# A change to a kernel

A Trainium2 kernel in Tile for eight cores. Each change is traced through the code before it is run; then its result is given, and at the end why.

## The inputs

From the reference program:

~~~python
D_MODEL = 1024
BATCH = 1
SEQ = 1024
DEPTH = 2
GRID_W = 64
ATTN_Q_HEADS = 8
ATTN_KV_HEADS = 2
ATTN_HEAD_DIM = 64
ATTN_WIDTH = ATTN_Q_HEADS * ATTN_HEAD_DIM
ATTN_KV_WIDTH = ATTN_KV_HEADS * ATTN_HEAD_DIM
Q_BLOCK = 128
RET_HEADS = 4
RET_HEAD_DIM = 128
RET_WIDTH = RET_HEADS * RET_HEAD_DIM
RET_CHUNK = 128
N_BRANCHES = 2
ROPE_THETA = 10000.0
EPS = 1e-6
IN_SPLITS = (ATTN_WIDTH, ATTN_KV_WIDTH, ATTN_KV_WIDTH, ATTN_WIDTH,
             RET_WIDTH, RET_WIDTH, RET_WIDTH, RET_WIDTH, N_BRANCHES * D_MODEL)
D_IN = sum(IN_SPLITS)
kernel_name = "hybrid_gqa_retention_gated_encoder"
_drawn_inputs = setup_float32
def setup_float32(seed: int = 0) -> dict:
    key = jax.random.key(0)
    ks = jax.random.split(key, 14)
    f32 = jnp.float32
    x = jax.random.normal(ks[0], (BATCH, SEQ, D_MODEL), f32)
    norm_g = 1.0 + 0.02 * jax.random.normal(ks[1], (DEPTH, D_MODEL), f32)
    w_in = jax.random.normal(ks[2], (DEPTH, D_MODEL, D_IN), f32) * D_MODEL ** -0.5
    attn_q_norm = 1.0 + 0.02 * jax.random.normal(ks[3], (DEPTH, ATTN_HEAD_DIM), f32)
    attn_k_norm = 1.0 + 0.02 * jax.random.normal(ks[4], (DEPTH, ATTN_HEAD_DIM), f32)
    base_logit = jnp.log(2.0 ** (5.0 + jnp.arange(RET_HEADS, dtype=f32)) - 1.0)
    ret_decay_fwd = base_logit[None] + 0.1 * jax.random.normal(ks[5], (DEPTH, RET_HEADS), f32)
    ret_decay_bwd = base_logit[None] + 0.1 * jax.random.normal(ks[6], (DEPTH, RET_HEADS), f32)
    ret_gn_w = 1.0 + 0.02 * jax.random.normal(ks[7], (DEPTH, RET_WIDTH), f32)
    w_branch_attn = jax.random.normal(ks[8], (DEPTH, ATTN_WIDTH, D_MODEL), f32) * ATTN_WIDTH ** -0.5
    w_branch_ret = jax.random.normal(ks[9], (DEPTH, RET_WIDTH, D_MODEL), f32) * RET_WIDTH ** -0.5
    w_out = jax.random.normal(ks[10], (DEPTH, D_MODEL, D_MODEL), f32) * D_MODEL ** -0.5
    final_norm_g = 1.0 + 0.02 * jax.random.normal(ks[11], (D_MODEL,), f32)
    return {"x": x, "norm_g": norm_g, "w_in": w_in, "attn_q_norm": attn_q_norm,
            "attn_k_norm": attn_k_norm, "ret_decay_fwd": ret_decay_fwd,
            "ret_decay_bwd": ret_decay_bwd, "ret_gn_w": ret_gn_w,
            "w_branch_attn": w_branch_attn, "w_branch_ret": w_branch_ret,
            "w_out": w_out, "final_norm_g": final_norm_g}
def setup_float32(seed=0):
    import zlib
    import numpy as np
    out = dict(_drawn_inputs(seed))
    spreads = {}
    factors = {'norm_g': 2.789,
     'attn_q_norm': 8.0,
     'attn_k_norm': 8.0,
     'ret_gn_w': 6.353,
     'final_norm_g': 2.831}
    for name, (base, spread) in spreads.items():
        noise = np.random.default_rng([zlib.crc32(name.encode()), seed]).standard_normal(out[name].shape)
        drawn = base * np.exp(spread * noise) if base else spread * noise
        out[name] = __import__('jax').numpy.asarray(drawn.astype(out[name].dtype))
    for name, factor in factors.items():
        out[name] = (out[name] * factor).astype(out[name].dtype)
    return out
def setup_inputs():
    return {k: jnp.asarray(v).astype(jnp.bfloat16) for k, v in setup_float32(0).items()}
~~~

## The kernel

This version passes the check below.

~~~python
import numpy as np
from concourse import mybir, bass
from concourse.masks import make_identity
from concourse.libnrt import PhysicalAddress, logical_to_physical_core_id
F32 = mybir.dt.float32
F16 = mybir.dt.float16
BF16 = mybir.dt.bfloat16
ALU = mybir.AluOpType
ACT = mybir.ActivationFunctionType
AX = mybir.AxisListType
P = 128
NR = 8
EPS = 1e-6
GROUP = [list(range(NR))]
QA, KA, VA, GA, QR, KR, VR, GR, GM = 0, 512, 640, 768, 1280, 1792, 2304, 2816, 3328
OFF_K, OFF_V, OFF_KR, OFF_VR, PAY = 0, 256, 388, 900, 1412
def input_shard_spec():
    return {"x": (None, ("core_a", "core_b"), None)}
def rope_tables():
    s = np.arange(1024)
    row, col = (s // 64).astype(np.float64), (s % 64).astype(np.float64)
    parts = []
    for hd in (64, 128):
        da = hd // 2
        inv = 10000.0 ** (-np.arange(0, da, 2) / da)
        ang = np.stack([row[:, None] * inv, col[:, None] * inv], axis=1)
        c, sn = np.cos(ang), np.sin(ang)
        parts.append(np.stack([c, c], axis=2).reshape(1024, hd))
        parts.append(np.stack([-sn, sn], axis=2).reshape(1024, hd))
    return np.concatenate(parts, axis=1).astype(np.float16)
def kernel(tc, ins, outs):
    nc = tc.nc
    V, S, G, T = nc.vector, nc.scalar, nc.gpsimd, nc.tensor
    pid = nc.sync.partition_id()
    par = pid % 2
    rope_d = nc.inline_tensor(rope_tables(), name="rope_tab")
    rank_d = nc.inline_tensor((np.arange(NR, dtype=np.float32) * P).reshape(NR, 1), name="rank_tab")
    w_in, w_ba, w_br, w_o = ins["w_in"], ins["w_branch_attn"], ins["w_branch_ret"], ins["w_out"]
    dma_log = []
    def ld(out, in_):
        d = nc.sync.dma_start(out=out, in_=in_)
        if len(dma_log) >= 2:
            tc.add_manual_dep(d.ins, dma_log[-2].ins.name,
                              mybir.DependencyInfo(mybir.DependencyClass.Sync, mybir.DependencyReason.DATA),
                              reason="bounded loads in flight")
        dma_log.append(d)
    with (
        tc.sbuf_pool(name="const", bufs=1) as cp,
        tc.sbuf_pool(name="wts", bufs=8) as wp,
        tc.sbuf_pool(name="work", bufs=1) as sp,
        tc.sbuf_pool(name="tmp", bufs=2) as tp,
        tc.psum_pool(name="psa", bufs=2) as pa,
        tc.psum_pool(name="psb", bufs=1) as pb,
        tc.psum_pool(name="psf", bufs=2) as pf,
        tc.psum_pool(name="pso", bufs=1) as po_,
    ):
        def t1k(shape, name):
            return tp.tile(shape, F16, name=name, tag="t1k", bufs=16)
        def t2k(shape, dt, name):
            return tp.tile(shape, dt, name=name, tag="t2k", bufs=4)
        xb = [sp.tile([P, 1024], BF16, name=f"xb{m}", tag=("tgL", "tgs")[m]) for m in range(2)]
        nc.sync.dma_start(out=xb[0][:], in_=ins["x"][0, bass.ds(par * P, P), :])
        nc.sync.dma_start(out=xb[1][:], in_=ins["x"][0, bass.ds((1 - par) * P, P), :])
        def wload(src, cols, tag="w"):
            width = sum(n for _, n in cols)
            t = wp.tile([P, 8, width], BF16, name="wt", tag=tag, bufs=2 if tag == "wkv" else 8)
            v = src.rearrange("(k p) c -> p k c", p=P)
            o = 0
            for c, n in cols:
                ld(t[:, :, o:o + n], v[:, :, bass.ds(c, n)])
                o += n
            return t
        def load_layer(l):
            d = {}
            wi = w_in[l]
            d["kv"] = wload(wi, [(KA + par * 64, 64), (VA + par * 64, 64)], "wkv")
            d["q"] = wload(wi, [(QR + par * 256, 256), (QA + par * 256, 256)])
            if l == 0:
                small_loads()
            d["kr"] = wload(wi, [(KR + par * 256, 256), (VR + par * 256, 256)])
            if l == 0:
                nc.sync.dma_start(out=gnw[:], in_=ins["ret_gn_w"].rearrange("l d -> (l d)").partition_broadcast(P))
            d["gg"] = wload(wi, [(GA + par * 256, 256), (GR + par * 256, 256)])
            for b in range(2):
                d[f"gm{b}"] = wload(wi, [(GM + b * 1024 + par * 512, 512)])
            for nm, src in (("wbr", w_br[l]), ("wba", w_ba[l])):
                t = wp.tile([P, 2, 4, 512], BF16, name="wt", tag="w")
                v = src.rearrange("(k p) c -> p k c", p=P)
                for j, c in ((0, par * 512), (1, (1 - par) * 512)):
                    ld(t[:, j], v[:, :, bass.ds(c, 512)])
                d[nm] = t
            for j, c in ((0, par * 512), (1, (1 - par) * 512)):
                t = wp.tile([P, 4, 1024], BF16, name="wt", tag="w")
                ld(t[:], w_o[l][bass.ds(c, 512), :].rearrange("(k p) c -> p k c", p=P))
                d[f"wo{j}"] = t
            if l == 0:
                nc.sync.dma_start(out=fng[:], in_=ins["final_norm_g"][:].partition_broadcast(P))
            return d
        rope = cp.tile([P, 2, 384], F16, name="rope")
        rk = cp.tile([P, 1], F32, name="rk")
        gn_rows = cp.tile([16, P], BF16, name="gn_rows")
        qkw = cp.tile([P, 2, 2, 64], BF16, name="qkw")
        dec = cp.tile([P, 2, 8], BF16, name="dec")
        gnw = cp.tile([P, 2, 512], BF16, name="gnw")
        fng = cp.tile([P, 1024], BF16, name="fng")
        nc.scalar.dma_start(out=gn_rows[:], in_=ins["norm_g"].rearrange("l (k p) -> (l k) p", p=P))
        nc.scalar.dma_start(out=dec[:, 0, :], in_=ins["ret_decay_fwd"].rearrange("l h -> (l h)").partition_broadcast(P))
        nc.scalar.dma_start(out=dec[:, 1, :], in_=ins["ret_decay_bwd"].rearrange("l h -> (l h)").partition_broadcast(P))
        def small_loads():
            nc.scalar.dma_start(out=qkw[:, 0], in_=ins["attn_q_norm"].rearrange("l d -> (l d)").partition_broadcast(P))
            nc.scalar.dma_start(out=qkw[:, 1], in_=ins["attn_k_norm"].rearrange("l d -> (l d)").partition_broadcast(P))
            nc.sync.dma_start(out=rk[:], in_=rank_d[bass.ds(pid, 1), :].to_broadcast([P, 1]))
            nc.sync.dma_start(out=rope[:, 0], in_=rope_d[bass.ds(pid * P, P), :])
            nc.sync.dma_start(out=rope[:, 1], in_=rope_d[bass.ds((pid // 2) * 256 + (1 - par) * P, P), :])
        wl = load_layer(0)
        ident32 = cp.tile([P, P], F32, name="ident32")
        ident = cp.tile([P, P], F16, name="ident")
        identb = cp.tile([16, 16], BF16, name="identb")
        make_identity(nc, ident32[:])
        V.tensor_copy(out=ident[:], in_=ident32[:])
        V.tensor_copy(out=identb[:], in_=ident32[0:16, 0:16])
        mhalf = cp.tile([P, 8], F32, name="mhalf")
        V.memset(mhalf[:], -0.5)
        iot = sp.tile([P, 8, P], F32, name="iot", tag="AT", bufs=2)
        G.iota(iot[:], pattern=[[-P, 8], [1, P]], base=0, channel_multiplier=-1, allow_small_or_imprecise_dtypes=True)
        gps = pb.tile([P, 16], BF16, name="psb")
        T.transpose(gps[:], gn_rows[:], identb[:])
        gT = cp.tile([P, 16], F32, name="gT")
        V.tensor_copy(out=gT[:], in_=gps[:])
        lg = cp.tile([P, 16], F32, name="lg")
        l1 = cp.tile([P, 16], F32, name="l1")
        nlg = cp.tile([P, 16], F32, name="nlg")
        dflat = dec[:].rearrange("p a b -> p (a b)")
        V.tensor_scalar(l1[:], dflat, -1.0, None, ALU.mult)
        V.tensor_tensor(l1[:], l1[:], dflat, ALU.min)
        S.activation(l1[:], l1[:], ACT.Exp)
        S.activation(l1[:], l1[:], ACT.Ln, bias=1.0)
        V.tensor_scalar(lg[:], dflat, 0.0, None, ALU.min)
        V.tensor_tensor(lg[:], lg[:], l1[:], ALU.subtract)
        V.tensor_scalar(nlg[:], lg[:], -1.0, None, ALU.mult)
        kscale = cp.tile([P, 1], F32, name="kscale")
        V.memset(kscale[:], float(np.log(P ** -0.5)))
        atab = cp.tile([P, 2, 2, 2, 2, 64], F16, name="atab")
        def make_atab(l):
            for t in range(2):
                sc = 0.125 if t == 0 else 1.0
                w = qkw[:, t, l, :]
                wv = w.rearrange("p (a f j) -> p a f j", a=2, f=2)
                for m in range(2):
                    V.scalar_tensor_tensor(atab[:, l, t, m, 0, :], rope[:, m, 0:64], sc, w, ALU.mult, ALU.mult)
                    sv = rope[:, m, 64:128].rearrange("p (a f j) -> p a f j", a=2, f=2)
                    ov = atab[:, l, t, m, 1, :].rearrange("p (a f j) -> p a f j", a=2, f=2)
                    for f in range(2):
                        V.scalar_tensor_tensor(ov[:, :, f, :], sv[:, :, f, :], sc, wv[:, :, 1 - f, :], ALU.mult, ALU.mult)
        gnh = cp.tile([P, 2, 512], F16, name="gnh")
        dpos = cp.tile([P, 8, P], F16, name="dpos")
        dneg = cp.tile([P, 8, P], F16, name="dneg")
        dm = [cp.tile([P, 2, 4, 2, 2, P], F16, name=f"dm{l}") for l in range(2)]
        def make_masks(l):
            for h in range(4):
                i = l * 4 + h
                s, hh = h // 2, h % 2
                ef = t2k([P, 8, P], F16, "ef")
                eb = t2k([P, 8, P], F16, "eb")
                S.activation(ef[:], dpos[:], ACT.Exp, scale=lg[:, i:i + 1], bias=kscale[:, 0:1])
                S.activation(eb[:], dneg[:], ACT.Exp, scale=nlg[:, 8 + i:9 + i], bias=kscale[:, 0:1])
                for m in range(2):
                    b = m ^ s
                    V.tensor_tensor(dm[l][:, s, :, m, hh, :], ef[:, b::2, :], eb[:, b::2, :], ALU.min)
        pay = [cp.tile([P, PAY], F16, name=f"pay{l}") for l in range(2)]
        every = cp.tile([P, NR, PAY], F16, name="every")
        qT = cp.tile([65, 8, P], F16, name="qT")
        qrT = cp.tile([P, 4, P], F16, name="qrT")
        ug = cp.tile([P, 2, 512], F16, name="ug")
        tgR = cp.tile([P, 2, 512], F16, name="tgR")
        hTr = cp.tile([P, 8, P], F16, name="hTr")
        nmz = cp.tile([P, 8, 65], F16, name="nmz")
        G.memset(nmz[:], 0.0)
        for l in range(2):
            G.memset(pay[l][:, OFF_K:OFF_K + 256], 0.0)
            G.memset(pay[l][64:65, OFF_K:OFF_K + 256], 1.0)
            G.memset(pay[l][:, OFF_V:OFF_V + 132], 2.0)
        def rstd_of(ss, n, inv):
            ms = tp.tile([P, 8], F32, name="ms", bufs=4)
            r = tp.tile([P, 8], F32, name="rs", bufs=4)
            V.tensor_scalar(ms[:, 0:n], ss, inv, EPS, ALU.mult, ALU.add)
            G.tensor_tensor(r[:, 0:n], ms[:, 0:n], mhalf[:, 0:n], ALU.pow)
            return r
        def rope_rot(dst, t, tabc, tabs, nh, hd):
            a = t1k([P, 512], "ra")
            b = t1k([P, 512], "rb")
            n = nh * hd
            q = hd // 4
            av = a[:, 0:n].rearrange("p (h d) -> p h d", h=nh)
            tv = t.rearrange("p (h d) -> p h d", h=nh)
            V.tensor_tensor(av, tv, tabc.unsqueeze(1).to_broadcast([P, nh, hd]), ALU.mult)
            t5 = t.rearrange("p (h a f j) -> p h a f j", h=nh, a=2, f=2)
            b5 = b[:, 0:n].rearrange("p (h a f j) -> p h a f j", h=nh, a=2, f=2)
            s4 = tabs.rearrange("p (a f j) -> p a f j", a=2, f=2)
            for f in range(2):
                V.tensor_tensor(
                    b5[:, :, :, f, :], t5[:, :, :, 1 - f, :],
                    s4[:, :, f, :].unsqueeze(1).to_broadcast([P, nh, 2, q]), ALU.mult)
            V.tensor_tensor(dst, a[:, 0:n], b[:, 0:n], ALU.add)
        def qk_rstd(z, nh):
            n = nh * 64
            sq = t2k([P, 512], F32, "sq")
            S.activation(sq[:, 0:n].rearrange("p (h d) -> p h d", h=nh), z, ACT.Square)
            ss = tp.tile([P, 8], F32, name="ss", bufs=4)
            V.tensor_reduce(ss[:, 0:nh], sq[:, 0:n].rearrange("p (h d) -> p h d", h=nh), AX.X, ALU.add)
            return rstd_of(ss[:, 0:nh], nh, 1.0 / 64)
        def sumsq(src, ss_col, eng):
            junk = t2k([P, 1024], F16, "junk")
            n = src.shape[-1]
            if eng == "act":
                S.activation(junk[:, 0:n], src, ACT.Square, accum_out=ss_col)
            else:
                V.tensor_tensor_reduce(junk[:, 0:n], src, src, 1.0, 0.0, ALU.mult, ALU.add, ss_col)
        def norm_T(src, r, l, dst):
            xs = t2k([P, 1024], F16, "xs")
            pt = pb.tile([P, 8, P], F16, name="psb")
            for hf in range(2):
                sl = slice(hf * 512, hf * 512 + 512)
                V.tensor_scalar(xs[:, sl], src[:, sl], r[:, 0:1], None, ALU.mult)
                for k in range(hf * 4, hf * 4 + 4):
                    T.transpose(pt[:, k, :], xs[:, k * P:(k + 1) * P], ident[:])
            V.tensor_tensor(dst[:, 0:4], pt[:, 0:4], gT[:, l * 8:l * 8 + 4].unsqueeze(2).to_broadcast([P, 4, P]), ALU.mult)
            for k in range(4, 8):
                S.activation(dst[:, k], pt[:, k], ACT.Copy, scale=gT[:, l * 8 + k:l * 8 + k + 1])
        def each_arm():
            for arm in tc.SwitchCoreId([mybir.EngineType.Pool], n=256):
                lg_ = arm.logical
                r = lg_ % 8
                pd = logical_to_physical_core_id(lg_ - r + (r ^ 1), arm.node_id_4, trn_type="TRN2")
                yield r % 2, arm.pa, PhysicalAddress.from_phys(pd)
        def fused_pair(cc, sem, moves):
            for p_, me, peer in each_arm():
                ts = []
                for k, (dst, src0, src1) in enumerate(moves):
                    n = 8 // len(moves)
                    m0 = ((1 << n) - 1) << (k * n)
                    ts.append(bass.RemoteDMATransfer(
                        dma_engine_mask=m0, src=src0, dst=bass.Dst(dst(p_), rid=me.rid, pnc=me.pnc, write_sem=sem.sem)))
                    ts.append(bass.RemoteDMATransfer(
                        dma_engine_mask=m0 << 8, src=src1, dst=bass.Dst(dst(p_), rid=peer.rid, pnc=peer.pnc, write_sem=sem.sem)))
                cc.remote_dma_fused(ts)
        def to_peer(cc, sem, dst, src):
            for p_, me, peer in each_arm():
                cc.remote_dma(dst, src, remote_sem=sem, pid=peer.pnc, routing_id=peer.rid, dma_engine_mask=0xffff)
        x = cp.tile([P, 1024], F32, name="x")
        ssx = cp.tile([P, 2, 2], F32, name="ssx")
        for l in range(2):
            w = wl
            shared = [every[:], qT[:], qrT[:], ug[:], tgR[:], hTr[:]]
            with tc.collective(replica_groups=GROUP, shared_outs=shared, sems=6) as cc:
                hTo = sp.tile([P, 8, P], F16, name="hTo")
                hTp = hTr
                if l == 0:
                    hTp = sp.tile([P, 8, P], F16, name="hTp", tag="goT")
                    for m, eng in ((0, "act"), (1, "dve")):
                        ss = tp.tile([P, 8], F32, name="ss", bufs=4)
                        sumsq(xb[m][:], ss[:, 0:1], eng)
                        norm_T(xb[m], rstd_of(ss[:, 0:1], 1, 1.0 / 1024), l, (hTo, hTp)[m])
                    make_atab(0)
                    G.tensor_copy(out=x[:], in_=xb[0][:])
                    V.tensor_scalar(dpos[:], iot[:], rk[:, 0:1], 0.0, ALU.add, ALU.max)
                    V.tensor_scalar(dneg[:], iot[:], rk[:, 0:1], 0.0, ALU.add, ALU.min)
                else:
                    ss = tp.tile([P, 8], F32, name="ss", bufs=4)
                    V.tensor_tensor(ss[:, 0:1], ssx[:, 0, 0:1], ssx[:, 0, 1:2], ALU.add)
                    norm_T(x, rstd_of(ss[:, 0:1], 1, 1.0 / 1024), l, hTo)
                    to_peer(cc, cc.sems[4], hTr[:], hTo[:])
                    cc.wait_inc(cc.sems[4], 16, acquire=[hTr[:]])
                hTs = (hTo, hTp)
                def zmm(nm, m, c0, n, ps):
                    for k in range(8):
                        T.matmul(ps, lhsT=hTs[m][:, k, :], rhs=w[nm][:, k, c0:c0 + n], start=(k == 0), stop=(k == 7))
                py = pay[l]
                qsT = sp.tile([64, 2, 4, P], F16, name="qsT")
                qsR = sp.tile([P, 2, 2, P], F16, name="qsR")
                ugs = sp.tile([P, 2, 512], F16, name="ugs", tag="mT")
                qro, qrr, kr_ = [None] * 2, [None] * 2, [None] * 2
                def k_z(m, ps):
                    zmm("kv", m, 0, 128, ps[:, m * 128:(m + 1) * 128])
                def k_chain(ps):
                    zk = t1k([P, 2, 128], "zk")
                    S.copy(zk[:], ps[:, 0:256].rearrange("p (m c) -> p m c", m=2))
                    kn = t1k([P, 2, 64], "kn")
                    for m in range(2):
                        rope_rot(kn[:, m], zk[:, m, 0:64], atab[:, l, 1, m, 0, :], atab[:, l, 1, m, 1, :], 1, 64)
                    rs = qk_rstd(zk[:, :, 0:64], 2)
                    kro = t1k([P, 2, 64], "kro")
                    V.tensor_tensor(kro[:], kn[:], rs[:, 0:2].unsqueeze(2).to_broadcast([P, 2, 64]), ALU.mult)
                    G.tensor_copy(out=py[:, OFF_V:OFF_V + 132].rearrange("p (m c) -> p m c", m=2)[:, :, 0:64], in_=zk[:, :, 64:128])
                    return kro
                def k_T(kro):
                    pt = pb.tile([P, 4, P], F16, name="psb")
                    for m in range(2):
                        T.transpose(pt[0:64, m, :], kro[:, m], ident[:])
                    V.tensor_copy(out=py[0:64, OFF_K:OFF_K + 256].rearrange("p (m c) -> p m c", m=2), in_=pt[0:64, 0:2, :])
                    with tc.high_priority():
                        return cc.remote_dma_broadcast_einops(every[:, :, 0:OFF_KR], py[:, 0:OFF_KR], remote_sem=cc.sems[0],
                                                              repeat="R p f -> S p R f")
                def q_z(m):
                    ps = pa.tile([P, 2, 512], F32, name="psa")
                    zmm("q", m, 0, 512, ps[:, 0])
                    zq = t1k([P, 512], "zk")
                    S.copy(zq[:], ps[:, 0])
                    qn = t1k([P, 256], "qn")
                    qrr[m] = t1k([P, 256], "krr")
                    qro[m] = t1k([P, 256], "qro")
                    rs = qk_rstd(zq[:, 256:512].rearrange("p (h d) -> p h d", h=4), 4)
                    rope_rot(qn[:], zq[:, 256:512], atab[:, l, 0, m, 0, :], atab[:, l, 0, m, 1, :], 4, 64)
                    rope_rot(qrr[m][:], zq[:, 0:256], rope[:, m, 128:256], rope[:, m, 256:384], 2, P)
                    V.tensor_tensor(
                        qro[m][:].rearrange("p (h d) -> p h d", h=4), qn[:].rearrange("p (h d) -> p h d", h=4),
                        rs[:, 0:4].unsqueeze(2).to_broadcast([P, 4, 64]), ALU.mult)
                def q_T(m):
                    pt = pb.tile([P, 6, P], F16, name="psb")
                    for h in range(2):
                        T.transpose(pt[:, h, :], qrr[m][:, h * P:(h + 1) * P], ident[:])
                    for h in range(4):
                        T.transpose(pt[0:64, 2 + h, :], qro[m][:, h * 64:(h + 1) * 64], ident[:])
                    S.copy(qsR[:, m], pt[:, 0:2, :])
                    V.tensor_copy(out=qsT[:, m], in_=pt[0:64, 2:6, :])
                def kr_z(m):
                    ps = pa.tile([P, 2, 512], F32, name="psa")
                    zmm("kr", m, 0, 512, ps[:, 0])
                    zr = t1k([P, 256], "zr")
                    S.copy(zr[:], ps[:, 0, 0:256])
                    S.copy(py[:, OFF_VR + m * 256:OFF_VR + (m + 1) * 256], ps[:, 0, 256:512])
                    kr_[m] = t1k([P, 256], "krr")
                    rope_rot(kr_[m][:], zr[:], rope[:, m, 128:256], rope[:, m, 256:384], 2, P)
                def kr_T(m):
                    pt = pb.tile([P, 2, P], F16, name="psb")
                    for h in range(2):
                        T.transpose(pt[:, h, :], kr_[m][:, h * P:(h + 1) * P], ident[:])
                    S.copy(py[:, OFF_KR + m * 256:OFF_KR + (m + 1) * 256].rearrange("p (g q) -> p g q", g=2), pt[:])
                def gg_mm(m, ps, ks):
                    for k in ks:
                        T.matmul(ps[:, 0], lhsT=hTs[m][:, k, :], rhs=w["gg"][:, k, :], start=(k == 0), stop=(k == 7))
                def gg_out(m, ps):
                    th = t2k([P, 512], F32, "th")
                    S.activation(th[:], ps[:, 0], ACT.Tanh, scale=0.5)
                    V.scalar_tensor_tensor(ugs[:, m], th[:], 1.0, ps[:, 0], ALU.add, ALU.mult)
                with tc.manual_schedule(engines={mybir.EngineType.PE}):
                    kps = pf.tile([P, 512], F32, name="psf")
                    k_z(0, kps)
                    q_z(0)
                    k_z(1, kps)
                    kro = k_chain(kps)
                    q_z(1)
                    kr_z(0)
                    inca = k_T(kro)
                    kr_z(1)
                    q_T(0)
                    ps = pa.tile([P, 2, 512], F32, name="psa")
                    gg_mm(0, ps, range(0, 4))
                    q_T(1)
                    with tc.high_priority():
                        fused_pair(cc, cc.sems[1], [
                            (lambda p_: qT[0:64, p_ * 4:p_ * 4 + 4, :], qsT[:, 0], qsT[:, 1]),
                            (lambda p_: qrT[:, p_ * 2:p_ * 2 + 2, :], qsR[:, 0], qsR[:, 1])])
                    gg_mm(0, ps, range(4, 8))
                    gg_out(0, ps)
                    kr_T(0)
                    kr_T(1)
                    with tc.high_priority():
                        incb = cc.remote_dma_broadcast_einops(every[:, :, OFF_KR:PAY], py[:, OFF_KR:PAY], remote_sem=cc.sems[5],
                                                              repeat="R p f -> S p R f")
                    ps = pa.tile([P, 2, 512], F32, name="psa")
                    gg_mm(1, ps, range(8))
                    gg_out(1, ps)
                fused_pair(cc, cc.sems[2], [(lambda p_: ug[:, p_, :], ugs[:, 0], ugs[:, 1])])
                cc.wait_inc(cc.sems[0], inca, acquire=[every[:, :, 0:OFF_KR]])
                cc.wait_inc(cc.sems[1], 16, acquire=[qT[:], qrT[:]])
                cc.wait_inc(cc.sems[5], incb, acquire=[every[:, :, OFF_KR:PAY]])
                cc.wait_inc(cc.sems[2], 16, acquire=[ug[:]])
                if l == 0:
                    make_masks(0)
                    V.tensor_scalar(gnh[:], gnw[:], 0.5, None, ALU.mult)
                ev = every
                for g in range(2):
                    for h in range(4):
                        ps = pa.tile([P, 2, 512], F32, name="psa")
                        for j in range(2):
                            T.matmul(ps[:, j], lhsT=qT[0:64, g * 4 + h, :],
                                     rhs=ev[0:64, g + 4 * j:g + 4 * j + 3:2, OFF_K:OFF_K + 256], start=True, stop=True)
                        V.tensor_reduce(nmz[:, g * 4 + h, 64:65], ps[:], AX.XY, ALU.max, negate=True)
                    pt = pb.tile([P, 4, P], F16, name="psb")
                    for h in range(4):
                        T.transpose(pt[0:65, h, :], nmz[:, g * 4 + h, :], ident[:])
                    V.tensor_copy(out=qT[64:65, g * 4:g * 4 + 4, :], in_=pt[64:65])
                goT = sp.tile([P, 8, P], F16, name="goT", tag="goT")
                goa = sp.tile([P, 512], F16, name="goa")
                def attend(g):
                    PT = sp.tile([P, 4, 2, 4, P], F16, name="PT", tag="PT", bufs=2)
                    for j in range(4):
                        for m in range(2):
                            ps = pf.tile([P, 512], F32, name="psf")
                            o = OFF_K + m * P
                            T.matmul(ps[:], lhsT=ev[0:65, 2 * j + g, o:o + P],
                                     rhs=qT[0:65, g * 4:g * 4 + 4, :], start=True, stop=True)
                            S.activation(PT[:, j, m].rearrange("p h q -> p (h q)"), ps[:], ACT.Exp)
                    poa = po_.tile([P, 4, 65], F32, name="pso")
                    for h in range(4):
                        for j in range(4):
                            for m in range(2):
                                o = OFF_V + m * 66
                                T.matmul(poa[:, h, :], lhsT=PT[:, j, m, h, :], rhs=ev[:, 2 * j + g, o:o + 65],
                                         start=(j == 0 and m == 0), stop=(j == 3 and m == 1))
                    rec = tp.tile([P, 4, 1], F32, name="rec")
                    V.reciprocal(rec[:], poa[:, :, 64:65])
                    oa = t1k([P, 4, 64], "oa")
                    V.tensor_tensor(oa[:], poa[:, :, 0:64], rec[:].to_broadcast([P, 4, 64]), ALU.mult)
                    V.tensor_tensor(goa[:, g * 256:(g + 1) * 256], oa[:].rearrange("p h d -> p (h d)"),
                                    ug[:, g, 0:256], ALU.mult)
                    pt = pb.tile([P, 2, P], F16, name="psb")
                    for k in range(2):
                        T.transpose(pt[:, k, :], goa[:, g * 256 + k * P:g * 256 + (k + 1) * P], ident[:])
                    S.copy(goT[:, g * 2:g * 2 + 2, :], pt[:])
                attend(0)
                ugw = sp.tile([P, 2, 256], F16, name="ugw")
                G.tensor_tensor(ugw[:], ug[:, :, 256:512], gnh[:, l, :].rearrange("p (s c) -> p s c", s=2), ALU.mult)
                por = po_.tile([P, 4, P], F32, name="pso")
                for s in range(2):
                    AT = sp.tile([P, 4, 2, 2, P], F16, name="AT", tag="AT", bufs=2)
                    for jj in range(2):
                        pr = pa.tile([P, 2, 2, 2, P], F32, name="psa")
                        for j2 in range(2):
                            j = jj * 2 + j2
                            for m in range(2):
                                for hh in range(2):
                                    o = OFF_KR + (m * 2 + hh) * P
                                    T.matmul(pr[:, j2, m, hh, :], lhsT=ev[:, 2 * j + s, o:o + P], rhs=qrT[:, s * 2 + hh, :],
                                             start=True, stop=True)
                        V.tensor_tensor(AT[:, jj * 2:jj * 2 + 2], pr[:], dm[l][:, s, jj * 2:jj * 2 + 2], ALU.mult)
                    for hh in range(2):
                        for j in range(4):
                            for m in range(2):
                                o = OFF_VR + m * 256 + hh * P
                                T.matmul(por[:, s * 2 + hh, :], lhsT=AT[:, j, m, hh, :], rhs=ev[:, 2 * j + s, o:o + P],
                                         start=(j == 0 and m == 0), stop=(j == 3 and m == 1))
                gor = sp.tile([P, 512], F16, name="gor")
                bst = tp.tile([P, 4, 6], F32, name="bst")
                mv = tp.tile([P, 4, 2], F32, name="mv")
                for h in range(4):
                    V.bn_stats(bst[:, h, :], por[:, h, :])
                for h in range(4):
                    V.bn_aggr(mv[:, h, :], bst[:, h, :])
                rr = rstd_of(mv[:, :, 1], 4, 1.0)
                nmr = tp.tile([P, 4], F32, name="nmr")
                V.scalar_tensor_tensor(nmr[:], mv[:, :, 0], -1.0, rr[:, 0:4], ALU.mult, ALU.mult)
                yr = t1k([P, 512], "yr")
                for h in range(4):
                    S.activation(yr[:, h * P:(h + 1) * P], por[:, h, :], ACT.Identity, scale=rr[:, h:h + 1], bias=nmr[:, h:h + 1])
                V.tensor_tensor(gor[:], yr[:], ugw[:].rearrange("p s c -> p (s c)"), ALU.mult)
                pt = pb.tile([P, 4, P], F16, name="psb")
                for k in range(4):
                    T.transpose(pt[:, k, :], gor[:, k * P:(k + 1) * P], ident[:])
                S.copy(goT[:, 4:8, :], pt[:])
                attend(1)
                tgL = sp.tile([P, 2, 512], F16, name="tgL", tag="tgL")
                tgs = sp.tile([P, 2, 512], F16, name="tgs", tag="tgs")
                for m, dst in ((1, tgs), (0, tgL)):
                    for b in range(2):
                        ps = pf.tile([P, 512], F32, name="psf")
                        zmm(f"gm{b}", m, 0, 512, ps[:])
                        S.activation(dst[:, b], ps[:], ACT.Tanh, scale=0.5)
                    if m == 1:
                        to_peer(cc, cc.sems[3], tgR[:], tgs[:])
                cc.wait_inc(cc.sems[3], 16, acquire=[tgR[:]])
                if l == 0:
                    wl = load_layer(1)
                    make_masks(1)
                    make_atab(1)
                mT = sp.tile([P, 8, P], F16, name="mT", tag="mT")
                pss = []
                for c in range(2):
                    ps = pa.tile([P, 2, 512], F32, name="psa")
                    pss.append(ps)
                    for k in range(4):
                        T.matmul(ps[:, 1], lhsT=goT[:, 4 + k, :], rhs=w["wbr"][:, c, k, :], start=(k == 0), stop=(k == 3))
                    for k in range(4):
                        T.matmul(ps[:, 0], lhsT=goT[:, k, :], rhs=w["wba"][:, c, k, :], start=(k == 0), stop=(k == 3))
                po = None
                for c, tg in ((0, tgL), (1, tgR)):
                    ps = pss[c]
                    m0 = t1k([P, 512], "m0")
                    m1 = t1k([P, 512], "m1")
                    mm = t1k([P, 512], "mm")
                    V.scalar_tensor_tensor(m1[:], tg[:, 1], 1.0, ps[:, 1], ALU.add, ALU.mult)
                    V.scalar_tensor_tensor(m0[:], tg[:, 0], 1.0, ps[:, 0], ALU.add, ALU.mult)
                    V.tensor_tensor(mm[:], m0[:], m1[:], ALU.add)
                    pt = pb.tile([P, 4, P], F16, name="psb")
                    for k in range(4):
                        T.transpose(pt[:, k, :], mm[:, k * P:(k + 1) * P], ident[:])
                    S.copy(mT[:, c * 4:c * 4 + 4, :], pt[:])
                    if po is None:
                        po = pa.tile([P, 2, 512], F32, name="psa")
                    for cc_ in range(2):
                        cs = slice(cc_ * 512, cc_ * 512 + 512)
                        for k in range(4):
                            T.matmul(po[:, cc_], lhsT=mT[:, c * 4 + k, :], rhs=w[f"wo{c}"][:, k, cs],
                                     start=(c == 0 and k == 0), stop=(c == 1 and k == 3))
                for c in range(2):
                    cs = slice(c * 512, c * 512 + 512)
                    V.scalar_tensor_tensor(x[:, cs], po[:, c], 0.5, x[:, cs], ALU.mult, ALU.add)
                    sumsq(x[:, cs], ssx[:, l, c:c + 1], "act")
        ysend = sp.tile([P, 1024], BF16, name="ysend", tag="tgL")
        xf = sp.tile([P, 1024], F32, name="xf", tag="AT", bufs=2)
        G.tensor_tensor(xf[:, 0:512], x[:, 0:512], fng[:, 0:512], ALU.mult)
        V.tensor_tensor(xf[:, 512:1024], x[:, 512:1024], fng[:, 512:1024], ALU.mult)
        ss = tp.tile([P, 8], F32, name="ss", bufs=4)
        V.tensor_tensor(ss[:, 0:1], ssx[:, 1, 0:1], ssx[:, 1, 1:2], ALU.add)
        r = rstd_of(ss[:, 0:1], 1, 1.0 / 1024)
        V.tensor_scalar(ysend[:, 0:512], xf[:, 0:512], r[:, 0:1], None, ALU.mult)
        S.activation(ysend[:, 512:1024], xf[:, 512:1024], ACT.Copy, scale=r[:, 0:1])
        yev = [wp.tile([P, NR, 512], BF16, name=f"yev{c}", tag="w") for c in range(2)]
        with tc.collective(replica_groups=GROUP, shared_outs=[yev[0][:], yev[1][:]], sems=2) as cc:
            for c in range(2):
                cs = slice(c * 512, c * 512 + 512)
                inc = cc.remote_dma_broadcast_einops(yev[c][:], ysend[:, cs], remote_sem=cc.sems[c], repeat="R p f -> S p R f")
            for c in range(2):
                cc.wait_inc(cc.sems[c], inc, acquire=[yev[c][:]])
        for c in range(2):
            cs = slice(c * 512, c * 512 + 512)
            nc.sync.dma_start(out=outs[0][0].rearrange("(r p) c -> p r c", p=P)[:, :, cs], in_=yev[c][:])
~~~

## The check

Each version is built for the chip and then run in the instruction-level simulator with its race detector on. The run must end, and the outputs must be finite and agree with the reference within bounds. A version can fail by a data race, a semaphore race, a deadlock, NaN or inf, wrong values, a read of memory that it has not written, or a refusal by the build. The simulator fills memory that was never written with NaN and refuses most reads of bytes that still belong to an earlier tile. Tile gives a tile its slot at its first write; tiles of one tag take their slots in the order in which the code first writes them, while other ready work may be reordered; a deadlock over slots is found when the kernel is built.

## Change 1, to the kernel above

~~~diff
--- before.py
+++ after.py
@@ -1,7 +1,7 @@
 import numpy as np
 from concourse import mybir, bass
 from concourse.masks import make_identity
-from concourse.libnrt import PhysicalAddress, logical_to_physical_core_id
+from concourse.libnrt import PhysicalAddress, get_dma_mask_from_physical, logical_to_physical_core_id
 F32 = mybir.dt.float32
 F16 = mybir.dt.float16
 BF16 = mybir.dt.bfloat16
@@ -152,7 +152,6 @@
                     ov = atab[:, l, t, m, 1, :].rearrange("p (a f j) -> p a f j", a=2, f=2)
                     for f in range(2):
                         V.scalar_tensor_tensor(ov[:, :, f, :], sv[:, :, f, :], sc, wv[:, :, 1 - f, :], ALU.mult, ALU.mult)
-        gnh = cp.tile([P, 2, 512], F16, name="gnh")
         dpos = cp.tile([P, 8, P], F16, name="dpos")
         dneg = cp.tile([P, 8, P], F16, name="dneg")
         dm = [cp.tile([P, 2, 4, 2, 2, P], F16, name=f"dm{l}") for l in range(2)]
@@ -160,8 +159,8 @@
             for h in range(4):
                 i = l * 4 + h
                 s, hh = h // 2, h % 2
-                ef = t2k([P, 8, P], F16, "ef")
-                eb = t2k([P, 8, P], F16, "eb")
+                ef = tp.tile([P, 8, P], F16, name="ef", bufs=1)
+                eb = tp.tile([P, 8, P], F16, name="eb", bufs=1)
                 S.activation(ef[:], dpos[:], ACT.Exp, scale=lg[:, i:i + 1], bias=kscale[:, 0:1])
                 S.activation(eb[:], dneg[:], ACT.Exp, scale=nlg[:, 8 + i:9 + i], bias=kscale[:, 0:1])
                 for m in range(2):
@@ -378,7 +377,7 @@
                 cc.wait_inc(cc.sems[2], 16, acquire=[ug[:]])
                 if l == 0:
                     make_masks(0)
-                    V.tensor_scalar(gnh[:], gnw[:], 0.5, None, ALU.mult)
+                    V.tensor_scalar(gnw[:], gnw[:], 0.5, None, ALU.mult)
                 ev = every
                 for g in range(2):
                     for h in range(4):
@@ -421,7 +420,7 @@
                     S.copy(goT[:, g * 2:g * 2 + 2, :], pt[:])
                 attend(0)
                 ugw = sp.tile([P, 2, 256], F16, name="ugw")
-                G.tensor_tensor(ugw[:], ug[:, :, 256:512], gnh[:, l, :].rearrange("p (s c) -> p s c", s=2), ALU.mult)
+                G.tensor_tensor(ugw[:], ug[:, :, 256:512], gnw[:, l, :].rearrange("p (s c) -> p s c", s=2), ALU.mult)
                 por = po_.tile([P, 4, P], F32, name="pso")
                 for s in range(2):
                     AT = sp.tile([P, 4, 2, 2, P], F16, name="AT", tag="AT", bufs=2)
@@ -518,11 +517,18 @@
         S.activation(ysend[:, 512:1024], xf[:, 512:1024], ACT.Copy, scale=r[:, 0:1])
         yev = [wp.tile([P, NR, 512], BF16, name=f"yev{c}", tag="w") for c in range(2)]
         with tc.collective(replica_groups=GROUP, shared_outs=[yev[0][:], yev[1][:]], sems=2) as cc:
-            for c in range(2):
-                cs = slice(c * 512, c * 512 + 512)
-                inc = cc.remote_dma_broadcast_einops(yev[c][:], ysend[:, cs], remote_sem=cc.sems[c], repeat="R p f -> S p R f")
-            for c in range(2):
-                cc.wait_inc(cc.sems[c], inc, acquire=[yev[c][:]])
+            for arm in tc.SwitchCoreId([mybir.EngineType.Pool], n=256):
+                rank = arm.logical % 8
+                phys = [logical_to_physical_core_id(arm.logical - rank + k, arm.node_id_4, trn_type="TRN2") for k in range(8)]
+                root = PhysicalAddress.from_phys(phys[0])
+                masks = [get_dma_mask_from_physical(p, phys[0]) for p in phys]
+                for c in range(2):
+                    cs = slice(c * 512, c * 512 + 512)
+                    cc.remote_dma(yev[c][:, rank, :], ysend[:, cs], remote_sem=cc.sems[c], pid=root.pnc, routing_id=root.rid,
+                                  dma_engine_mask=masks[rank])
+                if rank == 0:
+                    for c in range(2):
+                        cc.wait_inc(cc.sems[c], sum(bin(k).count("1") for k in masks), acquire=[yev[c][:]])
         for c in range(2):
             cs = slice(c * 512, c * 512 + 512)
             nc.sync.dma_start(out=outs[0][0].rearrange("(r p) c -> p r c", p=P)[:, :, cs], in_=yev[c][:])
~~~

### Trace

1. The hunks, in order.
 - The import adds `get_dma_mask_from_physical`.
 - The const tile `gnh` (F16, 2048 B per partition) goes.
 - `ef` and `eb` leave tag `t2k` (4 slots) for tags of their own, `bufs=1`, 2048 B each.
 - `gnw` (BF16) is halved in place, and `ugw` reads `gnw[:, l, :]`.
 - The closing broadcast into `yev[0]`, `yev[1]` on `cc.sems[0]`, `cc.sems[1]` becomes one `remote_dma` per column half to rank 0's core, with masks. The two `wait_inc` calls sit under `if rank == 0`. The final `nc.sync.dma_start` lines are unchanged.

2. Does net growth of 2048 B fit? Sizes are in bytes per partition, rounded to 32.
 - const: rope 1536, rk 32, gn_rows 256, qkw 512, dec 32, gnw 2048, fng 2048, ident32 512, ident 256, identb 32, mhalf 32, gT/lg/l1/nlg 256, kscale 32, atab 2048, dpos and dneg 4096, dm 16384, pay 5696, every 22592, qT 2048, qrT 1024, ug 2048, tgR 2048, hTr 2048, nmz 1056, x 4096, ssx 32. Sum 72800.
 - wts: 8 × 8192 + 2 × 2048 = 69632.
 - work: tgL, tgs, hTo, goT, qsT, mT at 2048 each = 12288; qsR, goa, ugw, gor at 1024 each = 4096; PT 16384; AT 8192. Sum 40960.
 - tmp: t1k 16384, t2k 8192, ms/rs/ss 384, rec/bst/mv/nmr 384, ef and eb 4096. Sum 29440.
 - Total 212832. The Trainium skill gives 224 KiB active less 16 KiB of descriptor scratch: about 208 KiB. The sum just fits. Any small constants that the builder itself keeps are not printed. Keeping `gnh` would have given 214880, over the limit. The margin is thin, but the printed tiles fit.

3. Can `ef` and `eb` with one slot deadlock or be overwritten early? For h=0, ScalarE writes `ef` and `eb`, then VectorE reads both twice through `ALU.min` into `dm[l]`. For h=1 the new `ef` waits for h=0's two readers, which depend only on h=0's activations. h=3 is the same, and `make_masks(1)` starts after h=3's readers of layer 0. No reader needs a later tile of the tag, so there is no cycle. The remaining `t2k` users (sq, junk, xs, th) only lose competitors. Closed by the `V.tensor_tensor(dm[l]...)` line, run once for each `m`, being the only reader.

4. Is the in-place halving applied exactly once, with the right bytes? `gnw` is loaded under `if l == 0` in `load_layer(0)`, and `load_layer(1)` skips that line. The multiply is also under `if l == 0` and covers both layers' 512 columns, so layer 1 reads halved values. Halving normal bf16 weights around 6 changes only the exponent. Input and output have identical ranges, so no partial overlap arises. `G.tensor_tensor` takes F16 `ug` and BF16 `gnw`, both in SBUF, and computes elementwise in fp32. Nothing wrong here.

5. Do the arrival counts on the root agree with the waits? Each sender adds one increment per engine in its mask if the rule is the one used elsewhere: `to_peer` uses `0xffff` and waits 16, and `fused_pair` uses two 8-bit masks and waits 16. The new wait is `sum(bin(k).count("1") for k in masks)` over all eight senders to rank 0, and sender `rank` uses `masks[rank]`, computed with the same arguments. For sem 0 that is senders 0 through 7 for c=0; sem 1 takes c=1. The full sum is needed, so no subset can satisfy the wait. The mask function's body is not printed; the count is self-consistent whatever it returns.

6. Do addresses agree? Sender `rank` writes `yev[c][:, rank, :]`, shape [128, 512] BF16, from `ysend[:, cs]`, also [128, 512] BF16. Rank 0 writes index 0, rank 3 index 3, rank 7 index 7. On the root all eight rows of both tiles are filled, 512 columns each. `"(r p) c -> p r c"` then places row block r correctly. The root's output DMAs follow `wait_inc(..., acquire=[yev[c][:]])`. The root is right.

7. What does a non-root core, say rank 1, hold in `yev`? Every `remote_dma` names `pid=root.pnc, routing_id=root.rid`, and `root` comes from `phys[0]` in all arms. No transfer names rank 1 as destination. The old code's `repeat="R p f -> S p R f"` filled every core; the new code fills only rank 0. Rank 1 also runs no `wait_inc`, so nothing arrives and nothing is awaited.

8. Does rank 1 read it anyway? The last loop, `nc.sync.dma_start(out=outs[0][0]..., in_=yev[c][:])`, stands outside `SwitchCoreId` and has no rank condition. So ranks 1 to 7 read all of `yev[0]` and `yev[1]`, 8192 B per partition each.

9. What lies in those bytes? Tag `w` has eight slots. Each layer takes nine tiles of it: q, kr, gg, gm0, gm1, wbr, wba, wo0, wo1. That is eighteen before `yev`, so tiles 19 and 20 reuse slots of layer 1 weights: slot indices 2 and 3 in cyclic order, held by earlier weight tiles. On ranks 1 to 7 no store under the name `yev` replaces them. The simulator refuses most reads of bytes still belonging to an earlier tile.

10. Could this be harmless? If only rank 0's output is compared, values elsewhere do not matter, but the read itself still executes on ranks 1 to 7. Whether listing `yev` in `shared_outs` counts as giving those bytes a new owner on each core is not shown, nor is which cores' outputs are compared. `shared_outs` by itself moves no data.

11. Could the run stop earlier? Ranks 1 to 7 wait for nothing in the final collective, so no semaphore starves. Rank 0 receives all eight contributions. Nothing before the final DMAs fails by the lines above.

12. Weighing. Space is close but fits, the mask tiles drain, the halved weights are correct and the root's counts match. The one fault is certain on every schedule: seven cores read `yev` that nothing writes on them, from slots last holding weights. The forecast is a refused stale read, with wrong values behind it if the read were allowed and compared. The remaining chance of a pass lies in a check that considers only rank 0 and an ownership rule that `shared_outs` satisfies.

Verdict before the run: it reads memory that it has not written, or goes out of bounds (chance of passing: 33 in 100).

### Result

The version read memory that it had not written, or went out of bounds.

~~~text
concourse.bass_interp.WorkerFailure: Worker process crashed during simulation: 2 (exit code 1), 3 (exit code 1), 4 (exit code 1), 5 (exit code 1), 6 (exit code 1), 7 (exit code 1), 8 (exit code 1)
Worker 2 raised RuntimeError: Attempt to read data for sbuf tensor yev0_3436 (id: 253) accessed memory that's potentially conflicting with
- wt_1635 (line 66, id: 141)
(The other workers' errors are in this exception's `raised`, and on stderr.)
~~~

## Trying a fix

Step 8 of the trace found this fault. Worker 2's read of `yev0_3436` is the unguarded final `nc.sync.dma_start`, and `wt_1635` is the weight tile that step 9 expects there. Workers 2 to 8 fail. The repair confines the output DMAs to the arm that receives `yev`.

~~~diff
--- before.py
+++ after.py
@@ -530,5 +530,5 @@
                     for c in range(2):
                         cc.wait_inc(cc.sems[c], sum(bin(k).count("1") for k in masks), acquire=[yev[c][:]])
-        for c in range(2):
-            cs = slice(c * 512, c * 512 + 512)
-            nc.sync.dma_start(out=outs[0][0].rearrange("(r p) c -> p r c", p=P)[:, :, cs], in_=yev[c][:])
+                    for c in range(2):
+                        cs = slice(c * 512, c * 512 + 512)
+                        nc.gpsimd.dma_start(out=outs[0][0].rearrange("(r p) c -> p r c", p=P)[:, :, cs], in_=yev[c][:])
~~~

Only rank 0 now reads `yev`, and a read inside its arm waits for that arm's announced count. The DMAs move to the Pool queue because the switch covers only Pool. No tile grows. The risks are that the check may want finite outputs from ranks 1 to 7, which now write none, and that the masks or a plain DMA inside an arm may hide a second fault. Chance of passing: 70 in 100.

The patched version passed the check.

The run confirms that confining the reads of `yev` to the arm of rank 0 cures the fault; the patched version was not run on a chip. The root-only sends stay. The patch adds no wait, but it moves both stores from the sync queue to the Pool queue, a move that was not tested alone. The pass also shows that the check accepts ranks 1 to 7 storing nothing.

## Why change 1 failed

The rule that decides is in the check's text: most reads of bytes that still belong to an earlier tile are refused, and this DMA's read of `yev` is one of them. Before the change `repeat="R p f -> S p R f"` protected the unguarded loop. A count cannot: `wait_inc` only declares it, and the padding that the join adds carries no data. On a chip (not run) ranks 1 to 7 would store old weights to their `outs[0]`; whether that harms is not printed.

The trace in hindsight. Steps 7 to 9 decided it. Two statements are false: step 7 says "nothing is awaited", and step 11 says that ranks 1 to 7 "wait for nothing in the final collective". The join pads the other arms to the largest count, so in the failing version the reads after it wait on those ranks too, for counts that bring no data. Step 5's "two 8-bit masks" is inexact: it holds for the one-move call on `cc.sems[2]`, while the two-move call on `cc.sems[1]` uses four 4-bit masks, which still add up to 16. Step 2's 212832 B holds when recounted. The slot indices in step 9 assume cyclic order; the message confirms only a `wt` tile. One doubt in step 10 is settled: `shared_outs` did not make the bytes readable. Which outputs are compared stays unprinted, though the patched version passes with rank 0 alone storing.

To carry over. When a broadcast to all cores becomes sends to one root, list every later read of the destination that runs on all cores, and check that each such core still receives those bytes, or confine the read to the cores that do.
